# A change to a kernel

A Trainium2 kernel in raw Bass. Each change is traced through the code before it is run; then its result is given, and at the end why.

## The inputs

From the reference program:

~~~python
D_MODEL = 1024
BATCH = 1
SEQ = 512
DEPTH = 2
CHUNK = 64
N_A_LAYERS = DEPTH // 2
N_B_LAYERS = DEPTH - N_A_LAYERS
MLA_HEADS = 8
Q_LORA = 384
KV_LORA = 256
NOPE_DIM = 128
ROPE_DIM = 64
V_DIM = 128
ROPE_THETA = 10000.0
Q_BLOCK = 128
B_HEADS = 16
B_HEAD_DIM = 64
LEFT_CHUNKS = 8
BAND = (LEFT_CHUNKS + 1) * CHUNK
MAX_REL = 256
REL_TABLE = MAX_REL + CHUNK
D_FF = -(-8 * D_MODEL // (3 * 256)) * 256
EPS = 1e-6
DEPTH_2 = 1
N_HEADS = 8
HEAD_DIM = 64
N_KV_GROUPS = 2
HEADS_PER_GROUP = N_HEADS // N_KV_GROUPS
ATTN_WIDTH = N_HEADS * HEAD_DIM
KV_WIDTH = N_KV_GROUPS * HEAD_DIM
CMP_BLOCK = 32
CMP_STRIDE = 16
CMP_HIDDEN = 128
SEL_BLOCK = 64
SEL_TOP = 16
WINDOW = 512
Q_CHUNK = 64
FORCE_BONUS = 1.0e4
NEG_INF = -1.0e30
CONV_CH = 512
CONV_WIDTH = 31
FFN_DIM = 2816
FFN_CONV_WIDTH = 3
NORM_EPS = 1e-6
IN_SIZES = (ATTN_WIDTH, KV_WIDTH, KV_WIDTH, KV_WIDTH, KV_WIDTH, KV_WIDTH, KV_WIDTH,
            3 * N_HEADS, 2 * CONV_CH, 2 * D_MODEL)
N_IN = sum(IN_SIZES)
def setup_inputs(seed=0):
    out = dict(first_inputs(seed))
    for name, value in second_inputs(seed + 1).items():
        if name != "x":
            out[name + "_2"] = value
    return out
def setup_inputs(seed=0):
    import zlib
    import numpy as np
    out = dict(_drawn_inputs(seed))
    spreads = {}
    factors = {'norm1_g_2': 4.783,
     'cmp_pe_k_2': 8.0,
     'cmp_pe_v_2': 7.585,
     'cmp_k_w1_2': 5.377,
     'cmp_k_w2_2': 5.47,
     'conv_dw_b_2': 8.0,
     'conv_ln_g_2': 5.845,
     'conv_ln_b_2': 22.098,
     'norm2_g_2': 2.827,
     'ffn_dw_b_2': 7.447}
    for name, (base, spread) in spreads.items():
        noise = np.random.default_rng([zlib.crc32(name.encode()), seed]).standard_normal(out[name].shape)
        drawn = base * np.exp(spread * noise) if base else spread * noise
        out[name] = __import__('jax').numpy.asarray(drawn.astype(out[name].dtype))
    for name, factor in factors.items():
        out[name] = (out[name] * factor).astype(out[name].dtype)
    return out
~~~

## The kernel

This version passes the check below. Parts that the changes do not touch are left out, as marked.

~~~python
import numpy as np
import concourse.bass as bass
from concourse import mybir
from concourse.alu_op_type import AluOpType as ALU
F32 = mybir.dt.float32
F32R = mybir.dt.float32r
I32 = mybir.dt.int32
ACT = mybir.ActivationFunctionType
AX = mybir.AxisListType
P = 128
T = 512
D = 1024
KD = D // P
FF = 2816
KF = FF // P
QL, KVL = 384, 256
HEADS_A, NOPE, ROPE = 8, 128, 64
PAIRS_B = 8
PAIRS_C = 4
QT = T // P
# ... lines 21 to 27 left out
HUGE = 3.0e38
# ... lines 29 to 31 left out
    at = 0
# ... lines 33 to 44 left out
        for half in range(2):
# ... lines 46 to 93 left out
        for half in range(2):
# ... lines 95 to 109 left out
    at, where = 0, {}
# ... lines 111 to 122 left out
def shape_constants():
    c = np.zeros((P, N_CONST), np.float32)
    def put(name, a):
        at, n = CONST_AT[name]
# ... lines 127 to 140 left out
    half = ROPE // 2
# ... lines 142 to 145 left out
class Signal:
    def __init__(self, nc, name, unit=1):
        self.sem, self.unit, self.value, self.after, self.known = nc.alloc_semaphore(name), unit, 0, {}, False
    def done(self, *keys):
        self.value += self.unit
        for key in keys:
            self.after[key] = self.value
        return self.sem, self.unit
    def at(self, key):
        return self.sem, self.after[key] if self.known else 1
# ... lines 156 to 158 left out
    def wait_ge(self, sem, value):
        return self
    def then_inc(self, sem, value):
        return self
# ... lines 163 to 166 left out
def build(nc, x_in, pos_in, stream, gains_in, consts_in, rel_in, w1_in, out):
    n_units = weight_units(None)[0]
    KB = 1024
# ... lines 170 to 172 left out
    HH, HL = X + 16 * KB, X + 32 * KB
    WR = X + 48 * KB
    Y = WR + 24 * KB
    R = Y + 16 * KB
    C = R + 88 * KB
    x = sb("x", [P, KD, T], X)
    hh = sb("hh", [P, KD, T], HH, F32R)
    hl = sb("hl", [P, KD, T], HL, F32R)
# ... lines 181 to 203 left out
    h2h = sb("h2h", [P, KD, T], R2, F32R)
    h2l = sb("h2l", [P, KD, T], R2 + 16 * KB, F32R)
    R3 = R2 + 32 * KB
    qB = [sb(f"qB{b}", [P, T], R3 + 2 * KB * b) for b in range(2)]
    kB = [sb(f"kB{b}", [P, T], R3 + 4 * KB + 2 * KB * b) for b in range(2)]
    vB = [sb(f"vB{b}", [P, QT, P], R3 + 8 * KB + 2 * KB * b) for b in range(2)]
    probsB = [sb(f"probsB{j}", [P, 1280], R3 + 12 * KB + 5 * KB * j) for j in range(2)]
    PTB = [sb(f"PTB{h}", [P, 1280], Y + 5 * KB * h) for h in range(2)]
    vtmpB = sb("vtmpB", [P, T], Y + 10 * KB)
# ... lines 213 to 224 left out
    tmp = [sb(f"tmp{j}", [P, T], C + 2 * KB * j) for j in range(8)]
    rs = [sb(f"rs{j}", [P, T], C + 16 * KB + 2 * KB * ((j + 2) % 3)) for j in range(3)]
# ... lines 227 to 233 left out
    stat = sb("stat", [P, 64], C3)
# ... lines 235 to 243 left out
    bank = [nc.alloc_psum_tensor(f"bank{j}", [P, T], F32) for j in range(8)]
    def cc(name, a=0, n=None):
        o, w = CONST_AT[name]
        return cst[:, o + a:o + a + (w if n is None else n)]
    def gg(name, k=0, n=1):
        return gn[:, GAIN_AT[name][0] + k:GAIN_AT[name][0] + k + n]
    ident, ones = cc("ident"), cc("ones")
# ... lines 251 to 259 left out
    proj, summed = Signal(nc, "projected"), Signal(nc, "summed")
    scored, turned, mixed = Signal(nc, "scored"), Signal(nc, "transposed"), Signal(nc, "mixed")
    high, squared, expd = Signal(nc, "high_part"), Signal(nc, "squared"), Signal(nc, "exponent")
    spread, made = Signal(nc, "transposed_copied"), Signal(nc, "function_applied")
    evicted, low, stats = Signal(nc, "evicted"), Signal(nc, "low_part"), Signal(nc, "statistic")
    normed, joined, formed = Signal(nc, "normalised"), Signal(nc, "joined"), Signal(nc, "vector_formed")
    every = raw_in + x_got + bias_got + w1_got + [
# ... lines 267 to 277 stand in the diff
            slot.append(slot[last_in[j]] if j in last_in else
                        (sb(f"own_hi{u}", [P, 1024], at, F32R), sb(f"own_lo{u}", [P, 1024], at + 4 * KB, F32R)))
        else:
            j = min((0, 1), key=lambda i: last_in.get(i, -1))
            slot.append((whi[j], wlo[j]))
        before.append(last_in.get(j))
# ... lines 284 to 296 stand in the diff
        for u in range(2, n_units):
            e.wait_ge(*w_lo.at(u - 2))
            e.dma_start(raw[u % 2][:, :], stream[u, :, :]).then_inc(*raw_in[u % 2].done(u))
    def round_unit(e):
        u = turn["act"]
        turn["act"] += 1
        if u >= n_units:
            return
        e.wait_ge(*raw_in[u % 2].at(u))
        if before[u] is not None:
            e.wait_ge(*proj.at(("unit", before[u])))
        own_slot_free(e, u)
        e.activation(slot[u][0][:, :], raw[u % 2][:, :], ACT.Copy).then_inc(*w_hi.done(u))
# ... lines 310 to 314 left out
    def next_unit(e):
        u = turn["pe"]
        turn["pe"] += 1
        e.wait_ge(*w_lo.at(u))
        return u
    def product(e, u, blk, o, h, l, first, last):
        wh, wl = (w[:, blk * P:(blk + 1) * P] for w in slot[u])
        e.matmul(o, wh, h, start=first, stop=False)
        e.matmul(o, wh, l, start=False, stop=False)
        return e.matmul(o, wl, h, start=False, stop=last)
    def project(e, bk, hb, lb, key, ks=KD):
        u = next_unit(e)
        for k in range(ks):
            mm = product(e, u, k, bank[bk][:, :], hb[:, k, :], lb[:, k, :], k == 0, k == ks - 1)
        mm.then_inc(*proj.done(key, ("unit", u)))
# ... lines 330 to 342 left out
    def dve_min(e, n, t, pb, st, bias, scale):
        b, c = SPOT[t]
        e.tensor_tensor_reduce(out=pb[:, PO[t]:PO[t] + W(t)], in0=bank[b][:, c:c + W(t)], in1=bias[:, T - W(t):T],
                               scale=-scale, scalar=HUGE, op0=ALU.add, op1=ALU.min,
# ... lines 347 to 361 left out
    def dve_normalise(e, n, pb, st, gate=None):
# ... lines 363 to 398 left out
    def pe_token_major(e, n, src, banks=(5, 6)):
# ... lines 400 to 411 left out
    def dve_scale(e, bk, r, dst, key):
        e.tensor_tensor(dst, bank[bk][:, :], r[:, :], ALU.mult).then_inc(*evicted.done(key))
    def act_square(e, dst, src, key):
        e.activation(dst[:, :], src, ACT.Square).then_inc(*squared.done(key))
# ... lines 416 to 444 left out
        elif n in (2, 9):
            op = e.tensor_scalar(kk_[:, :], ang[:, :], float(1.0 / TWO_PI), 0.0 if n == 2 else 0.25, ALU.mult, ALU.add)
        elif n in (3, 10):
            op = e.tensor_scalar(kk_[:, :], kk_[:, :], MAGIC, None, ALU.add)
        elif n in (4, 11):
            op = e.tensor_scalar(kk_[:, :], kk_[:, :], -MAGIC, None, ALU.add)
        elif n in (5, 12):
            op = e.scalar_tensor_tensor(rr[:, :], kk_[:, :], -c1, ang[:, :], ALU.mult, ALU.add)
        elif n in (6, 13):
            op = e.scalar_tensor_tensor(rr[:, :], kk_[:, :], -c2, rr[:, :], ALU.mult, ALU.add)
        elif n in (7, 14):
# ... lines 456 to 557 left out
    SCALE_A = float(NOPE + ROPE) ** -0.5
# ... lines 559 to 592 left out
    def mla_values_pe(e, p, i):
        src = (vtmpB, tmp[7])[i]
# ... lines 595 to 619 left out
    SPOT_A = {(0, 0): (0, 0), (0, 2): (0, P), (0, 1): (4, 0), (0, 3): (1, 0),
              (1, 0): (2, 0), (1, 2): (2, P), (1, 1): (6, 0), (1, 3): (3, 0)}
    def mla_scores_pe(e, p):
        b = p % 2
        e.wait_ge(*formed.at(("rope", p)))
        for part, rotary in enumerate((((0, 0), (1, 0), (0, 2), (1, 2)), ((0, 1), (1, 1), (0, 3), (1, 3)))):
# ... lines 626 to 630 left out
            for h, t in rotary:
                bk, c = SPOT_A[h, t]
# ... lines 633 to 636 left out
            for h, t in sorted(rotary, key=lambda ht: (ht[1] == 3, ht)):
                bk, c = SPOT_A[h, t]
                e.matmul(bank[bk][:, c:c + W(t)], qn[b][h][:, t * P:(t + 1) * P], kn[b][h][:, 0:W(t)],
                         start=False, stop=True, skip_group_check=True).then_inc(*scored.done((("A", p), h, t)))
    def mla_mins_dve(e, p):
# ... lines 642 to 645 left out
        for h, t in ((0, 0), (0, 2), (1, 0), (1, 2), (0, 1), (1, 1), (0, 3), (1, 3)):
            if p and (h, t) == (0, 1):
                mla_out_dve(e, p - 1, 1)
            bk, c = SPOT_A[h, t]
            st, pb = 16 * h, probsA[h]
            e.wait_ge(*scored.at((("A", p), h, t if t else 2)))
            e.tensor_tensor_reduce(out=pb[:, PO[t]:PO[t] + W(t)], in0=bank[bk][:, c:c + W(t)], in1=maskA[:, T - W(t):T],
                                   scale=-SCALE_A, scalar=HUGE, op0=ALU.add, op1=ALU.min,
# ... lines 654 to 663 left out
    def mla_transposes_pe(e, p, h):
        if h == 0:
            e.wait_ge(*stats.at(((("A", p), 1), "min", 3)))
        for i, parts in enumerate(TURNED):
            if (h, i) == (1, 2):
                e.wait_ge(*spread.at((("A", p), 0, 2)))
            for k, c in parts:
                bk = (2 * h, 2 * h + 1, 4)[i]
# ... lines 672 to 677 left out
        for i, (at, w) in enumerate(((0, 512), (512, 512), (1024, 256))):
# ... lines 679 to 750 left out
    def mla_dve(e):
# ... lines 752 to 764 left out
        for p in range(NA):
# ... lines 766 to 773 left out
            if more:
                mla_evict_dve(e, p + 1, "qr")
                mla_evict_dve(e, p + 1, "k0")
                mla_evict_dve(e, p + 1, "k1")
                rope_dve(e, ("rope", p + 1), tmp[6], qr[(p + 1) % 2])
                mla_evict_dve(e, p + 1, "v0")
# ... lines 780 to 788 stand in the diff
                          stop=last and t == QT - 1, skip_group_check=True)
        return mm
    def spread_tokens_pe(e, bk, key, col):
        e.wait_ge(*stats.at((key, "tokens")))
        for t in range(QT):
# ... lines 794 to 817 stand in the diff
        e.wait_ge(*summed.at((key, "tokens")))
        e.activation(stat[:, 12:16], bank[7][:, 0:QT], ACT.Sqrt, scale=1.0 / D, bias=cc("eps"))\
            .then_inc(*made.done((key, "root")))
    def token_root_dve(e, key):
        e.wait_ge(*made.at((key, "root")))
        e.reciprocal(stat[:, 12:16], stat[:, 12:16]).then_inc(*stats.done((key, "tokens")))
    def out_pe(e, key):
        e.wait_ge(*low.at(("A", NA - 1, 1) if key == "oA" else ("B", PAIRS_B - 1)))
        for m in range(KD):
# ... lines 827 to 880 stand in the diff
        e.activation(stat[:, 16:20], bank[6][:, 0:QT], ACT.Sqrt, scale=1.0 / D, bias=cc("eps"))\
            .then_inc(*made.done((key, "root")))
        round_unit(e)
        e.wait_ge(*summed.at((key, "inverse")))
        e.activation(rs[0][:, :], bank[6][:, :], ACT.Copy).then_inc(*made.done((key, "inv")))
        if both:
            round_unit(e)
    def join_tile(e, key, post, k):
        tb = 2 + k % 4
        e.tensor_tensor(tmp[tb][:, :], y[:, k, :], bank[7][:, :], ALU.mult).then_inc(*formed.done((key, "scaled", k)))
# ... lines 891 to 897 stand in the diff
            if k + 1 < KD:
                join_tile(e, key, post, k + 1)
            dve_low(e, hl[:, k, :], x[:, k, :], gg(gain, k), hh[:, k, :], (key, k))
# ... lines 901 to 925 stand in the diff
                u = next_unit(e)
                if (half, kk) == (0, 0):
                    e.wait_ge(*low.at((key, KF - 2)))
                if (half, kk) == (0, KF // 2 - 1):
                    e.wait_ge(*low.at((key, KF - 1)))
                end = kk == KF // 2 - 1
                for r, m in ([(r, m) for m in range(4) for r in range(2)] if end
                             else [(r, m) for r in range(2) for m in (2, 3, 0, 1)]):
                    if kk == 0 and r == 0 and half == 0:
                        e.wait_ge(*evicted.at((key, ("gate", "up")[m % 2], KF - 1 if m < 2 else KF - 2)))
                    mm = product(e, u, 4 * r + m, bank[4 * half + m][:, :], fh[:, 2 * kk + r, :], fl[:, 2 * kk + r, :],
                                 kk == 0 and r == 0, end and r == 1)
                    if end and r == 1:
                        mm.then_inc(*(proj.done((key, "down", 4 * half + m), ("unit", u)) if m == 3
# ... lines 940 to 954 stand in the diff
                        e.wait_ge(*formed.at((key, "product", j - 1)))
                    e.activation(bank[4 + r][:, :], tmp[2 + r][:, :], ACT.Identity, scale=gg("fdw", (r * KF + j) * 3 + 2),
                                 bias=gg("fdwb", r * KF + j)).then_inc(*made.done((key, part, j)))
                e.wait_ge(*formed.at((key, "gate", j)))
            else:
                if j >= 2:
                    round_unit(e)
                e.wait_ge(*evicted.at((key, "gate", j)))
            g = tmp[4 if conv else 2]
            e.activation(g[:, :], (bank[4] if conv else g)[:, :], ACT.Silu).then_inc(*made.done((key, "silu", j)))
# ... lines 965 to 971 stand in the diff
            for m in range(4):
# ... lines 973 to 986 stand in the diff
            for r, part in enumerate(("gate", "up")):
                e.wait_ge(*proj.at((key, part, j)))
                if j and not conv:
                    e.wait_ge(*(low.at((key, j - 1)) if r else formed.at((key, "product", j - 1))))
                if j and conv:
                    e.wait_ge(*formed.at((key, part, j - 1)))
                dve_scale(e, 7 if (r, j) == (0, 2) else b0 + r, rs[0], tmp[2 + r][:, :], (key, part, j))
                if conv:
                    u, acc = tmp[2 + r], bank[4 + r]
                    e.wait_ge(*made.at((key, part, j)))
                    e.scalar_tensor_tensor(acc[:, 1:T], u[:, 0:T - 1], gg("fdw", (r * KF + j) * 3 + 1), acc[:, 1:T],
                                           ALU.mult, ALU.add).then_inc(*formed.done((key, part, j, 1)))
                    e.wait_ge(*formed.at((key, part, j, 1)))
                    e.scalar_tensor_tensor(acc[:, 2:T], u[:, 0:T - 2], gg("fdw", (r * KF + j) * 3), acc[:, 2:T],
                                           ALU.mult, ALU.add).then_inc(*formed.done((key, part, j)))
            g, u = (tmp[4], tmp[5]) if conv else (tmp[2], tmp[3])
            e.wait_ge(*made.at((key, "silu", j)))
            if conv:
                e.wait_ge(*formed.at((key, "up", j)))
            else:
                e.wait_ge(*evicted.at((key, "up", j)))
            e.tensor_tensor(u[:, :], (bank[5] if conv else u)[:, :], g[:, :], ALU.mult).then_inc(*formed.done((key, "product", j)))
            e.wait_ge(*formed.at((key, "product", j)))
            e.tensor_scalar(fh[:, j, :], u[:, :], 1.0, None, ALU.mult).then_inc(*formed.done((key, "high", j)))
            e.wait_ge(*formed.at((key, "high", j)))
            e.tensor_tensor(fl[:, j, :], u[:, :], fh[:, j, :].bitcast(F32), ALU.subtract).then_inc(*low.done((key, j)))
# ... lines 1013 to 1027 stand in the diff
    TURNED = (((0, 0),), ((1, 0), (3, 384)), ((2, 0),))
    TURNED_IN = ((0, 1, 4), (2, 3, 7))
    PT_AT = {0: 0, 1: 512, 3: 896, 2: 1024}
    def pair_scores_pe(e, n, qf, kf):
        for t in ORDER:
            for h in range(2):
                bk, c = PAIR_SPOT[h, t]
                r = slice(64 * h, 64 * h + 64)
                e.matmul(bank[bk][:, c:c + W(t)], qf[r, t * P:(t + 1) * P], kf[r, 0:W(t)], start=True, stop=True)\
                    .then_inc(*scored.done((n, h, bk)))
    def pair_mins_dve(e, n, h, pb, bias, scale):
        st = 16 * h
        for t in ORDER:
            bk, c = PAIR_SPOT[h, t]
            e.wait_ge(*scored.at((n, h, bk)))
            e.tensor_tensor_reduce(out=pb[:, PO[t]:PO[t] + W(t)], in0=bank[bk][:, c:c + W(t)], in1=bias[:, T - W(t):T],
                                   scale=-scale, scalar=HUGE, op0=ALU.add, op1=ALU.min,
                                   accum_out=stat[:, st + t:st + t + 1]).then_inc(*stats.done(((n, h), "min", t)))
    def pair_transposes_pe(e, n, probs):
        e.wait_ge(*stats.at(((n, 1), "min", ORDER[-1])))
        for h in range(2):
            for i, parts in enumerate(TURNED):
                for k, c in parts:
                    bk = TURNED_IN[h][i]
# ... lines 1052 to 1056 left out
    def pair_spread_act(e, n, PTs):
        for h in range(2):
            for i, (at, w) in enumerate(((0, 512), (512, 512), (1024, 256))):
                e.wait_ge(*turned.at((n, h, i)))
                e.activation(PTs[h][:, at:at + w], bank[TURNED_IN[h][i]][:, 0:w], ACT.Copy).then_inc(*spread.done((n, h, i)))
    def pair_times_v_pe(e, n, vf, PTs, first=True, last=True):
        e.wait_ge(*spread.at((n, 1, 2)))
        for k in range(QT):
            for h in range(2):
                mm = e.matmul(bank[7][64 * h:64 * h + 64, k * P:T], vf(k, h), PTs[h][:, PT_AT[k]:PT_AT[k] + T - k * P],
                              start=first and k == 0, stop=last and k == QT - 1, skip_group_check=True)
        mm.then_inc(*mixed.done(n))
    SCALE_B = 64.0 ** -0.5
    def load_bias(e, p, h):
        if p:
            e.wait_ge(*stats.at(((("B", p - 1), h), "min", 3)))
        elif h == 0:
            e.wait_ge(*bias_put.at(0))
        e.dma_start(biasB[h][:, :], bias_dram[2 * p + h, :, :]).then_inc(*bias_got[h].done(p))
# ... lines 1076 to 1086 stand in the diff
        e.tensor_scalar(corner, corner, 0.0, MASKED, ALU.mult, ALU.add).then_inc(*formed.done(("B", p, h, "mask")))
        e.wait_ge(*formed.at(("B", p, h, "mask")))
        if p:
# ... lines 1090 to 1118 stand in the diff
            if p:
                e.wait_ge(*low.at(("B", p - 1)))
            pair_transposes_pe(e, ("B", p), probsB)
            if more:
                e.wait_ge(*spread.at(("vB", p + 1)))
                project(e, 5, h2h, h2l, ("qB", p + 1))
            pair_times_v_pe(e, ("B", p), lambda k, h: vB[p % 2][:, k, 64 * h:64 * h + 64], PTB)
    def b_act(e):
        b_first_act(e)
        for p in range(PAIRS_B):
            more = p + 1 < PAIRS_B
            for h in range(2):
                if p:
                    e.wait_ge(*stats.at((((("B", p - 1), h)), "inv")))
# ... lines 1133 to 1145 left out
    def b_dve(e):
        b_first_dve(e)
        for p in range(PAIRS_B):
# ... lines 1149 to 1151 left out
            if more:
                e.wait_ge(*proj.at(("vB", p + 1)))
                if p == 0:
                    e.wait_ge(*turned.at(("vB", 0)))
                dve_scale(e, 5, rs[0], vtmpB[:, :], ("vB", p + 1))
            dve_normalise(e, (("B", p), 0), probsB[0], 0)
            dve_normalise(e, (("B", p), 1), probsB[1], 16)
            if more:
                e.wait_ge(*proj.at(("kB", p + 1)))
                dve_scale(e, 6, rs[0], kB[nb][:, :], ("kB", p + 1))
                e.wait_ge(*proj.at(("qB", p + 1)))
                dve_scale(e, 5, rs[0], qB[nb][:, :], ("qB", p + 1))
            e.wait_ge(*mixed.at(("B", p)))
            e.tensor_scalar(oh[:, p, :], bank[7][:, :], 1.0, None, ALU.mult).then_inc(*formed.done(("B", p, "high")))
# ... lines 1166 to 1172 stand in the diff
                project(e, 0, hh, hl, ("za", c))
                e.wait_ge(*evicted.at(("zg", c - 1)))
                project(e, 1, hh, hl, ("zg", c))
            for j in range(3):
                if (c, j) == (0, 0):
                    continue
                if (c, j) > (0, 1):
                    e.wait_ge(*evicted.at(("gate", 3 * c + j - 2 if j == 2 else 3 * c + j - (1 if j == 0 else 3))))
                if (c, j) == (0, 1):
                    project_and_root_pe(e, 2 + j % 2, hh, hl, ("gate", 3 * c + j), "j3")
                else:
                    project(e, 2 + j % 2, hh, hl, ("gate", 3 * c + j))
# ... lines 1185 to 1226 left out
        mm.then_inc(*mixed.done(("cmp", s)))
    def compress_act(e, s):
        e.wait_ge(*evicted.at(("pe", s)))
        e.activation(hid[s][:, 0:2 * N_CMP], bank[2][:, 0:2 * N_CMP], ACT.Gelu_apprx_tanh, bias=stat[:, 60 + s:61 + s])\
            .then_inc(*made.done(("hid", s)))
    def compress_dve(e, s):
# ... lines 1233 to 1240 stand in the diff
            if c:
                round_unit(e)
                round_unit(e)
            e.wait_ge(*evicted.at(("zg", c)))
            e.activation(tmp[3][:, :], tmp[3][:, :], ACT.Sigmoid).then_inc(*made.done(("zg", c)))
            for j in range(3):
# ... lines 1247 to 1281 left out
    def branch_act(e, br):
# ... lines 1283 to 1286 left out
        e.activation(kd[br][1][0:64, :], kd[br][1][64:128, :], ACT.Copy).then_inc(*made.done(("kd", br, 1)))
        round_unit(e)
        act_token_major(e, ("vC", br), vC[br])
    def branch_dve(e, br):
        e.wait_ge(*proj.at(("kd", br)))
        for g in range(2):
            r = slice(64 * g, 64 * g + 64)
            e.tensor_tensor(kd[br][g][r, :], bank[0][r, :], rs[0][r, :], ALU.mult).then_inc(*evicted.done(("kd", br, g)))
        e.wait_ge(*proj.at(("vC", br)))
        e.wait_ge(*turned.at(("vC", 0)) if br else made.at(("kp", 1, 3)))
        dve_scale(e, 1, rs[0], tmp[6][:, :], ("vC", br))
    def gate_act(e, i):
        e.wait_ge(*evicted.at(("gate", i)))
        e.activation(gsig[:, i, :], gsig[:, i, :], ACT.Sigmoid).then_inc(*made.done(("gate", i)))
    def gate_dve(e, i, bk):
# ... lines 1302 to 1310 stand in the diff
            zp = zpad[c % 2]
            e.wait_ge(*proj.at(("za", c)))
# ... lines 1313 to 1318 stand in the diff
            e.tensor_scalar(bank[6][:, :], zp[:, 0:T], gg("dw", c * TAPS), gg("dwb", c), ALU.mult, ALU.add)\
                .then_inc(*formed.done(("tap", c, 0)))
            e.tensor_scalar(bank[7][:, :], zp[:, 1:1 + T], gg("dw", c * TAPS + 1), None, ALU.mult)\
# ... lines 1322 to 1328 stand in the diff
                    e.scalar_tensor_tensor(tmp[4][:, :] if tap == TAPS - 1 else s, zp[:, tap:tap + T],
                                           gg("dw", c * TAPS + tap), s, ALU.mult, ALU.add).then_inc(*formed.done(("tap", c, tap)))
                    tap += 1
            e.wait_ge(*formed.at(("tap", c, TAPS - 1)))
            e.tensor_tensor(zc[:, c, :], tmp[4][:, :], bank[7][:, :], ALU.add).then_inc(*formed.done(("conv", c)))
        e.wait_ge(*formed.at(("conv", 3)))
        for s in range(2):
            e.wait_ge(*proj.at(("cmp", s)))
            dve_scale(e, s, rs[0], tmp[5 + s][:, :], ("cmp", s))
        e.wait_ge(*summed.at(("zc", 3)))
        e.tensor_scalar(rs[1][:, :], bank[7][:, :], -1.0 / CONV_C, None, ALU.mult).then_inc(*stats.done("centre"))
        e.wait_ge(*stats.at("centre"))
        for c in range(4):
            e.tensor_tensor(zc[:, c, :], zc[:, c, :], rs[1][:, :], ALU.add).then_inc(*formed.done(("centred", c)))
# ... lines 1343 to 1349 left out
            e.tensor_tensor(zc[:, c, :], zc[:, c, :], rs[2][:, :], ALU.mult).then_inc(*formed.done(("unit", c)))
# ... lines 1351 to 1398 left out
    def c_normalise_dve(e, n):
# ... lines 1400 to 1402 left out
        gate = gtok[:, :, 3 * h + 1 + br:3 * h + 2 + br].rearrange("p t a -> p (t a)")
# ... lines 1404 to 1418 left out
    def compressed_front_dve(e, p):
# ... lines 1420 to 1441 left out
        gate = gtok[:, :, 6 * p:6 * p + 6].rearrange("p t (e b) -> p t e b", b=3)[:, :, :, 0]
# ... lines 1443 to 1555 left out
                e.tensor_tensor(ol[:, p, :], bank[7][:, :], oh[:, p, :].bitcast(F32), ALU.subtract).then_inc(*low.done(("C", p)))
    mh = sb("merged_hi", [P, KD, T], Y, F32R)
    ml = sb("merged_lo", [P, KD, T], R + 64 * KB, F32R)
    def merge_pe(e):
        for m in range(KD):
# ... lines 1561 to 1568 left out
            mm.then_inc(*proj.done(("conv_br", m)))
            for k in range(4):
                mm = product(e, u, k, bank[ba][:, :], oh[:, k, :], ol[:, k, :], k == 0, k == 3)
            mm.then_inc(*proj.done(("attn_br", m), ("unit", u)))
        for m in range(KD):
            u = next_unit(e)
            if m < 2:
                e.wait_ge(*evicted.at(("conv_br", 6)))
            else:
                e.wait_ge(*joined.at(("x2", m - 2)))
            for k in range(KD):
                if m == 0:
# ... lines 1581 to 1589 stand in the diff
            e.wait_ge(*formed.at(("merge", m)))
# ... lines 1591 to 1606 stand in the diff
            e.wait_ge(*proj.at(("attn_br", m)))
            if m == 0:
                e.wait_ge(*made.at(("gate", 15)))
            e.tensor_tensor(tmp[ta][:, :], bank[ba][:, :], gsig[:, m, :], ALU.mult).then_inc(*evicted.done(("attn_br", m)))
            e.tensor_tensor(tmp[tb][:, :], bank[bb][:, :], gsig[:, 8 + m, :], ALU.mult).then_inc(*evicted.done(("conv_br", m)))
            e.wait_ge(*evicted.at(("conv_br", m)))
            e.tensor_tensor(tmp[ta][:, :], tmp[ta][:, :], tmp[tb][:, :], ALU.add).then_inc(*formed.done(("merge", m)))
            e.wait_ge(*high.at(("merge", m)))
            e.tensor_tensor(ml[:, m, :], tmp[ta][:, :], mh[:, m, :].bitcast(F32), ALU.subtract).then_inc(*low.done(("merge", m)))
        for m in range(KD):
            e.wait_ge(*proj.at(("x", m)))
# ... lines 1618 to 1625 stand in the diff
        e.wait_ge(*summed.at((("F2", "down"), "inverse")))
        for k in range(KD):
            e.scalar_tensor_tensor(y[:, k, :], x[:, k, :], gg("final", k), bank[7][:, :], ALU.mult, ALU.mult)\
                .then_inc(*joined.done(("out", k)))
    def final_act(e):
        for k in range(KD):
            e.wait_ge(*joined.at(("out", k)))
# ... lines 1633 to 1643 left out
    def tensor_program(e):
# ... lines 1645 to 1647 left out
        join_pe(e, "j0", ((2, ("F0", "gate", 0), False), (3, ("F0", "up", 0), False), (0, ("F0", "gate", 1), False),
                          (1, ("F0", "up", 1), False)))
        ffn_pe(e, "F0", False)
        b_pe(e)
        out_pe(e, "oB")
        join_pe(e, "j2", ((2, ("F1", "gate", 0), False), (3, ("F1", "up", 0), False), (0, ("F1", "gate", 1), False),
                          (1, ("F1", "up", 1), False)))
        ffn_pe(e, "F1", False)
        c_pe(e)
        merge_pe(e)
        ffn_pe(e, "F2", True)
    def scalar_program(e):
# ... lines 1660 to 1670 stand in the diff
        ffn_act(e, "F2", True)
        final_act(e)
    def vector_program(e):
# ... lines 1674 to 1684 stand in the diff
        ffn_dve(e, "F2", True)
        final_dve(e)
    def begin():
        turn.clear()
        turn.update(pe=0, act=0, turn_pe=0, turn_act=0)
# ... lines 1690 to 1755 left out
~~~

## The check

Each version is built for the chip and then run in the instruction-level simulator with its race detector on. The run must end, and the outputs must be finite and agree with the reference within bounds. A version can fail by a data race, a semaphore race, a deadlock, NaN or inf, wrong values, a read of memory that it has not written, or a refusal by the build. The simulator fills memory that was never written with NaN and refuses most reads of bytes that still belong to an earlier tile. The race detector takes semaphore waits and drains, with what follows from them, as order. Queue order serves between TensorE's matmuls and transposes, except in the row-tile case below; on another engine it does not order a compute instruction's write after an earlier compute instruction's read, whatever the distance. It also counts as data races, when nothing orders them, two engines on one PSUM bank and 32-partition quadrant, reads included; two matmuls from different row tiles of one tiling mode into one bank and quadrant; and two Pool instructions in which different Q7 cores both read or both write the same 16 partitions, the cores being counted from each operand's start partition. A wait on an engine's compute instruction covers its earlier compute instructions. Most reads of SBUF or PSUM bytes last written under another tensor's name are refused, padding included.

## Change 1, to the kernel above

~~~diff
--- before.py
+++ after.py
@@ -267,11 +267,11 @@
         gains_got, consts_got, pos_got, mask_got, rel_got, rel_put, bias_put, out_put, w_hi, w_lo, proj, summed, scored,
         turned, mixed, high, squared, expd, spread, made, evicted, low, stats, normed, joined, formed]
     turn = {}
-    FIRST = {"F0": 26, "B": 92, "F1": 124, "C": 190, "F2": 241}
-    OWN_AT = {"F0": (72, 80, 64), "B": (0, 8, 16), "F1": (48, 56, 36), "C": (0, 8, 16), "F2": (48, 56, 36)}
+    FIRST = {"F0": 26, "B": 92, "F1": 124, "C": 190}
+    OWN_AT = {"F0": (72, 80, 64), "B": (0, 8, 16), "F1": (48, 56, 36), "C": (0, 8, 16)}
     slot, before, last_in = [], [], {}
     for u in range(n_units):
-        own = [(n, i) for n in FIRST for i, d in enumerate(((-4, 0), (-3, 1), (4,))) if u - FIRST[n] in d]
+        own = [(n, i) for n in FIRST for i, d in enumerate(((-4, 0), (-3, 1), (3,))) if u - FIRST[n] in d]
         if own:
             j = own[0]
             at = R + KB * OWN_AT[j[0]][j[1]]
@@ -284,13 +284,11 @@
         last_in[j] = u
     def own_slot_free(e, u):
         for n, b in FIRST.items():
-            i = {-4: 1, -3: 3, 4: 5}.get(u - b)
+            i = {-4: 1, -3: 3, 3: 5}.get(u - b)
             if i is not None and n in ("B", "C"):
                 e.wait_ge(*proj.at(("unit", b - 11 + i)))
             elif i is not None and n == "F1":
                 e.wait_ge(*proj.at(("qB", PAIRS_B - 1)))
-            elif i is not None and n == "F2":
-                e.wait_ge(*evicted.at(("conv_br", KD - 1)))
             elif i == 5:
                 e.wait_ge(*high.at(("A", NA - 1, 1)))
     def load_units(e):
@@ -780,9 +778,9 @@
                 mla_evict_dve(e, p + 1, "v1")
             mla_out_dve(e, p, 0)
         mla_out_dve(e, NA - 1, 1)
-    def fill_clock(e, n):
+    def fill_clock(e, n, bk):
         for _ in range(n):
-            e.matmul(bank[5][:, 0:P], ones, ident, start=True, stop=True)
+            e.matmul(bank[bk][:, 0:P], ones, ident, start=True, stop=True)
     def token_sums_pe(e, bk, src, first, last):
         for t in range(QT):
             mm = e.matmul(bank[bk][:, t:t + 1], src[:, t * P:(t + 1) * P], ones[:, 0:1], start=first and t == 0,
@@ -794,24 +792,24 @@
             mm = e.matmul(bank[bk][:, t * P:(t + 1) * P], stat[:, col + t:col + t + 1].to_broadcast([P, P]), ident,
                           start=True, stop=True)
         mm.then_inc(*summed.done((key, "inverse")))
-    def add_square(e, key, m):
+    def add_square(e, key, m, through):
         e.wait_ge(*squared.at((key, m)))
         if m > 1:
             e.wait_ge(*formed.at((key, "sq", m - 1)))
-        e.tensor_tensor(tmp[7][:, :], tmp[7][:, :], tmp[m % 2][:, :], ALU.add).then_inc(*formed.done((key, "sq", m)))
-    def square_tile(e, key, m, src):
-        if m >= 3:
-            e.wait_ge(*formed.at((key, "sq", m - 2)))
-        act_square(e, tmp[m % 2] if m else tmp[7], src, (key, m))
-    def token_root_pe(e, key):
-        fill_clock(e, 2)
+        e.tensor_tensor(tmp[7][:, :], tmp[7][:, :], through[m % len(through)][:, :], ALU.add).then_inc(*formed.done((key, "sq", m)))
+    def square_tile(e, key, m, src, through):
+        if m > len(through):
+            e.wait_ge(*formed.at((key, "sq", m - len(through))))
+        act_square(e, through[m % len(through)] if m else tmp[7], src, (key, m))
+    def token_root_pe(e, key, spare):
+        fill_clock(e, 2, spare)
         e.wait_ge(*formed.at((key, "sq", KD - 2)))
         token_sums_pe(e, 7, tmp[7], True, False)
         e.wait_ge(*squared.at((key, KD - 1)))
-        token_sums_pe(e, 7, tmp[(KD - 1) % 2], False, True).then_inc(*summed.done((key, "tokens")))
-        fill_clock(e, 2)
+        token_sums_pe(e, 7, tmp[0], False, True).then_inc(*summed.done((key, "tokens")))
+        fill_clock(e, 2, spare)
         spread_tokens_pe(e, 7, key, 12)
-        fill_clock(e, 10)
+        fill_clock(e, 10, spare)
     def root_table_act(e, key):
         e.activation(stat[:, 28:29], cc("eps"), ACT.Sqrt).then_inc(*made.done((key, "table")))
     def token_root_act(e, key):
@@ -827,54 +825,71 @@
             if m >= 2:
                 e.wait_ge(*evicted.at((key, m - 2)))
             project(e, m % 2, oh, ol, (key, m))
-        token_root_pe(e, key)
+        token_root_pe(e, key, 6)
     def out_act(e, key):
         for m in range(KD - 1):
             round_unit(e)
-            if m in (1, 2):
+            if m in (1, 2, 3):
                 round_unit(e)
             e.wait_ge(*evicted.at((key, m)))
-            square_tile(e, key, m, y[:, m, :])
+            square_tile(e, key, m, y[:, m, :], bank[2:4])
             if m == KD - 3:
                 root_table_act(e, key)
         e.wait_ge(*proj.at((key, KD - 1)))
-        square_tile(e, key, KD - 1, bank[(KD - 1) % 2][:, :])
+        act_square(e, tmp[0], bank[(KD - 1) % 2][:, :], (key, KD - 1))
+        round_unit(e)
         token_root_act(e, key)
-        round_unit(e)
     def out_dve(e, key):
         for m in range(KD):
+            if m == KD - 1:
+                add_square(e, key, m - 1, bank[2:4])
             e.wait_ge(*(squared.at((key, m)) if m == KD - 1 else proj.at((key, m))))
             e.tensor_copy(y[:, m, :], bank[m % 2][:, :]).then_inc(*evicted.done((key, m)))
-            if m >= 2:
-                add_square(e, key, m - 1)
+            if 2 <= m < KD - 1:
+                add_square(e, key, m - 1, bank[2:4])
         token_root_dve(e, key)
     def join_pe(e, key, outs):
         us = [next_unit(e) for _ in outs]
+        def of_high(k, i):
+            bk, out_key, second = outs[i]
+            wh, wl = (w[:, k * P:(k + 1) * P] for w in slot[us[i]])
+            h = h2h if second else hh
+            e.wait_ge(*high.at((key, "second", k) if second else (key, k)))
+            e.matmul(bank[bk][:, :], wh, h[:, k, :], start=k == 0, stop=False)
+            e.matmul(bank[bk][:, :], wl, h[:, k, :], start=False, stop=False)
+        def of_low(k, i):
+            bk, out_key, second = outs[i]
+            e.wait_ge(*low.at((key, "second", k) if second else (key, k)))
+            mm = e.matmul(bank[bk][:, :], slot[us[i]][0][:, k * P:(k + 1) * P], (h2l if second else hl)[:, k, :],
+                          start=False, stop=k == KD - 1)
+            if k == KD - 1:
+                mm.then_inc(*proj.done(out_key, ("unit", us[i])))
         for k in range(KD):
-            for i, (u, (bk, out_key, second)) in enumerate(zip(us, outs)):
-                e.wait_ge(*low.at((key, "second", k) if second else (key, k)))
-                h, l = (h2h, h2l) if second else (hh, hl)
-                mm = product(e, u, k, bank[bk][:, :], h[:, k, :], l[:, k, :], k == 0, k == KD - 1)
-                if k == KD - 1:
-                    mm.then_inc(*proj.done(out_key, ("unit", u)))
+            for i in range(len(outs)):
+                of_high(k, i)
+            if k < KD - 1:
+                for i in range(len(outs)):
+                    of_low(k, i)
+        of_low(KD - 1, 2)
+        of_low(KD - 1, 3)
         e.wait_ge(*formed.at((key, "sq", KD - 1)))
         token_sums_pe(e, 6, tmp[7], True, True).then_inc(*summed.done((key, KD - 1)))
+        of_low(KD - 1, 0)
+        of_low(KD - 1, 1)
     def project_and_root_pe(e, bk, hb, lb, out_key, key):
         u = next_unit(e)
         for k in range(KD):
-            if k == 3:
+            if k == 1:
                 spread_tokens_pe(e, 6, key, 16)
             mm = product(e, u, k, bank[bk][:, :], hb[:, k, :], lb[:, k, :], k == 0, k == KD - 1)
         mm.then_inc(*proj.done(out_key, ("unit", u)))
-    def join_act(e, key, gain, second=None, both=True):
+    def join_act(e, key, gain, through, second=None, both=True):
         for k in range(KD):
             e.wait_ge(*joined.at((key, k)))
             e.activation(hh[:, k, :], x[:, k, :], ACT.Copy, scale=gg(gain, k)).then_inc(*high.done((key, k)))
-            square_tile(e, key, k, x[:, k, :])
+            square_tile(e, key, k, x[:, k, :], through)
             if second:
                 e.activation(h2h[:, k, :], x[:, k, :], ACT.Copy, scale=gg(second, k)).then_inc(*high.done((key, "second", k)))
-            if k == 2:
-                round_unit(e)
         join_root_act(e, key, both)
     def join_root_act(e, key, both=True):
         e.wait_ge(*summed.at((key, KD - 1)))
@@ -891,7 +906,7 @@
         e.wait_ge(*formed.at((key, "scaled", k)))
         e.scalar_tensor_tensor(x[:, k, :], tmp[tb][:, :], gg(post, k), x[:, k, :], ALU.mult, ALU.add)\
             .then_inc(*joined.done((key, k)))
-    def join_dve(e, key, before, post, gain, second=None):
+    def join_dve(e, key, before, post, gain, through, second=None):
         e.wait_ge(*summed.at((before, "inverse")))
         join_tile(e, key, post, 0)
         for k in range(KD):
@@ -901,25 +916,27 @@
             if second:
                 dve_low(e, h2l[:, k, :], x[:, k, :], gg(second, k), h2h[:, k, :], (key, "second", k))
             if k >= 2:
-                add_square(e, key, k - 1)
-        add_square(e, key, KD - 1)
+                add_square(e, key, k - 1, through)
+        add_square(e, key, KD - 1, through)
         join_root_dve(e, key)
     def join_root_dve(e, key):
         e.wait_ge(*made.at((key, "root")))
         e.reciprocal(stat[:, 16:20], stat[:, 16:20]).then_inc(*stats.done((key, "tokens")))
         e.wait_ge(*made.at((key, "inv")))
-    JOIN = {"F0": "j0", "F1": "j2", "F2": "x2"}
+    JOIN = {"F0": "j0", "F1": "j2"}
     def ffn_pe(e, key, conv):
         for j in range(KF):
             b0 = 2 - 2 * (j % 2)
-            if j < 2:
+            if j < (1 if conv else 2):
                 continue
-            if j == 2:
+            if j == 2 and not conv:
                 project_and_root_pe(e, 7, hh, hl, (key, "gate", j), JOIN[key])
             else:
-                e.wait_ge(*evicted.at((key, "gate", j - 2)))
+                if j >= 2:
+                    e.wait_ge(*evicted.at((key, "gate", j - 2)))
                 project(e, b0, hh, hl, (key, "gate", j))
-            e.wait_ge(*evicted.at((key, "up", j - 2)))
+            if j >= 2:
+                e.wait_ge(*evicted.at((key, "up", j - 2)))
             project(e, b0 + 1, hh, hl, (key, "up", j))
         for half in range(2):
             for kk in range(KF // 2):
@@ -940,15 +957,15 @@
                                       else proj.done((key, "down", 4 * half + m))))
                 if not end:
                     mm.then_inc(*proj.done(("unit", u)))
-        e.wait_ge(*evicted.at((key, "down", 5)))
-        token_root_pe(e, (key, "down"))
+        e.wait_ge(*evicted.at((key, "down", 0)))
+        token_root_pe(e, (key, "down"), 0)
     def ffn_act(e, key, conv):
         for j in range(KF):
-            if j >= 3:
+            if j >= (1 if conv else 3):
                 round_unit(e)
             if conv:
                 for r, part in enumerate(("gate", "up")):
-                    if r and j >= 2:
+                    if r:
                         round_unit(e)
                     e.wait_ge(*evicted.at((key, part, j)))
                     if j:
@@ -965,7 +982,7 @@
         for half in range(2):
             for kk in range(KF // 2 - half):
                 round_unit(e)
-                if half and kk in (4, 5) and not conv:
+                if half and kk in (4, 5, 6) and not conv:
                     round_unit(e)
             if half:
                 root_table_act(e, (key, "down"))
@@ -973,14 +990,14 @@
                 mi = 4 * half + m
                 if mi < KD - 1:
                     e.wait_ge(*evicted.at((key, "down", mi)))
-                    square_tile(e, (key, "down"), mi, (x if conv else y)[:, mi, :])
+                    square_tile(e, (key, "down"), mi, (x if conv else y)[:, mi, :], bank)
         if conv:
             e.wait_ge(*evicted.at((key, "down", KD - 1)))
         else:
             e.wait_ge(*proj.at((key, "down", KD - 1)))
-        square_tile(e, (key, "down"), KD - 1, x[:, KD - 1, :] if conv else bank[KD - 1][:, :])
+        act_square(e, tmp[0], x[:, KD - 1, :] if conv else bank[KD - 1][:, :], ((key, "down"), KD - 1))
+        round_unit(e)
         token_root_act(e, (key, "down"))
-        round_unit(e)
     def ffn_dve(e, key, conv):
         for j in range(KF):
             b0 = 2 - 2 * (j % 2)
@@ -1013,15 +1030,17 @@
         for half in range(2):
             for m in range(4):
                 mi = 4 * half + m
+                if mi == KD - 1:
+                    add_square(e, (key, "down"), mi - 1, bank)
                 e.wait_ge(*(squared.at(((key, "down"), mi)) if mi == KD - 1 and not conv else proj.at((key, "down", mi))))
                 if conv:
                     e.tensor_tensor(x[:, mi, :], bank[mi][:, :], x[:, mi, :], ALU.add).then_inc(*evicted.done((key, "down", mi)))
                 else:
                     e.tensor_copy(y[:, mi, :], bank[mi][:, :]).then_inc(*evicted.done((key, "down", mi)))
-                if mi >= 2 and m:
-                    add_square(e, (key, "down"), mi - 1)
+                if 2 <= mi < KD - 1 and m:
+                    add_square(e, (key, "down"), mi - 1, bank)
             if half == 0:
-                add_square(e, (key, "down"), 3)
+                add_square(e, (key, "down"), 3, bank)
         token_root_dve(e, (key, "down"))
     PAIR_SPOT = {(0, 0): (0, 0), (0, 2): (0, P), (0, 1): (4, 0), (0, 3): (1, 0),
                  (1, 0): (2, 0), (1, 2): (2, P), (1, 1): (6, 0), (1, 3): (3, 0)}
@@ -1076,11 +1095,11 @@
     def b_values_pe(e, p):
         e.wait_ge(*evicted.at(("vB", p)))
         for t in range(QT):
-            mm = e.transpose(bank[5][:, t * P:(t + 1) * P], vtmpB[:, t * P:(t + 1) * P], ident)
+            mm = e.transpose(bank[5 if p else 7][:, t * P:(t + 1) * P], vtmpB[:, t * P:(t + 1) * P], ident)
         mm.then_inc(*turned.done(("vB", p)))
     def b_values_act(e, p):
         e.wait_ge(*turned.at(("vB", p)))
-        e.activation(vB[p % 2][:, :, :], bank[5][:, :].rearrange("p (k c) -> p k c", c=P), ACT.Copy).then_inc(*spread.done(("vB", p)))
+        e.activation(vB[p % 2][:, :, :], bank[5 if p else 7][:, :].rearrange("p (k c) -> p k c", c=P), ACT.Copy).then_inc(*spread.done(("vB", p)))
     def b_mins_dve(e, p, h):
         e.wait_ge(*bias_got[h].at(p))
         corner = biasB[h][0:CHUNK, T - CHUNK:T]
@@ -1090,29 +1109,29 @@
             e.wait_ge(*turned.at((("B", p - 1), h, 2)))
         pair_mins_dve(e, ("B", p), h, probsB[h], biasB[h], SCALE_B)
     def b_first_pe(e):
-        join_pe(e, "j1", ((5, ("vB", 0), False), (0, ("kB", 0), False), (1, ("qB", 0), True)))
+        join_pe(e, "j1", ((3, ("vB", 0), False), (0, ("kB", 0), False), (1, ("qB", 0), True), (5, ("vB", 1), False)))
         spread_tokens_pe(e, 6, "j1", 16)
     def b_first_act(e):
-        join_act(e, "j1", "kvsrc", "pre1", False)
+        join_act(e, "j1", "kvsrc", (bank[2], bank[4]), "pre1", False)
         load_bias(e, 0, 0)
         load_bias(e, 0, 1)
         b_values_act(e, 0)
     def b_first_dve(e):
-        join_dve(e, "j1", ("F0", "down"), "fpost0", "kvsrc", "pre1")
+        join_dve(e, "j1", ("F0", "down"), "fpost0", "kvsrc", (bank[2], bank[4]), "pre1")
         dve_scale(e, 1, rs[0], qB[0][:, :], ("qB", 0))
         dve_scale(e, 0, rs[0], kB[0][:, :], ("kB", 0))
-        dve_scale(e, 5, rs[0], vtmpB[:, :], ("vB", 0))
+        dve_scale(e, 3, rs[0], vtmpB[:, :], ("vB", 0))
     def b_pe(e):
         b_first_pe(e)
         for p in range(PAIRS_B):
             more = p + 1 < PAIRS_B
-            e.wait_ge(*evicted.at(("qB", p) if p else ("kB", 0)))
+            e.wait_ge(*evicted.at(("qB", p) if p else ("vB", 0)))
             pair_scores_pe(e, ("B", p), qB[p % 2], kB[p % 2])
             if more:
                 if p == 0:
                     b_values_pe(e, 0)
-                    e.wait_ge(*spread.at(("vB", 0)))
-                project(e, 5, hh, hl, ("vB", p + 1))
+                else:
+                    project(e, 5, hh, hl, ("vB", p + 1))
                 e.wait_ge(*stats.at(((("B", p), 1), "min", 1)))
                 project(e, 6, hh, hl, ("kB", p + 1))
                 b_values_pe(e, p + 1)
@@ -1166,7 +1185,7 @@
             e.wait_ge(*formed.at(("B", p, "high")))
             e.tensor_tensor(ol[:, p, :], bank[7][:, :], oh[:, p, :].bitcast(F32), ALU.subtract).then_inc(*low.done(("B", p)))
     def c_first_pe(e):
-        join_pe(e, "j3", ((4, "g", False), (0, ("za", 0), False), (1, ("zg", 0), False), (2, ("gate", 0), False)))
+        join_pe(e, "j3", ((5, "g", False), (0, ("za", 0), False), (1, ("zg", 0), False), (2, ("gate", 0), False)))
         for c in range(4):
             if c:
                 e.wait_ge(*evicted.at(("za", c - 1)))
@@ -1233,8 +1252,8 @@
         e.wait_ge(*mixed.at(("cmp", s)))
         e.tensor_copy(stat[:, 60 + s:61 + s], bank[2][:, 64:65]).then_inc(*evicted.done(("pe", s)))
     def c_first_act(e):
-        join_act(e, "j3", "norm1")
-        e.wait_ge(*proj.at(("unit", FIRST["C"] + 4)))
+        join_act(e, "j3", "norm1", bank[3:5])
+        e.wait_ge(*proj.at(("unit", FIRST["C"] + 1)))
         for s in range(2):
             e.dma_start(w1[s][:, :, :], w1_in[s]).then_inc(*w1_got[s].done(0))
         for c in range(4):
@@ -1302,9 +1321,9 @@
         e.wait_ge(*proj.at(("gate", i)))
         e.tensor_tensor(gsig[:, i, :], bank[bk][:, :], rs[0][:, :], ALU.mult).then_inc(*evicted.done(("gate", i)))
     def c_first_dve(e):
-        join_dve(e, "j3", ("F1", "down"), "fpost1", "norm1")
+        join_dve(e, "j3", ("F1", "down"), "fpost1", "norm1", bank[3:5])
         e.wait_ge(*proj.at("g"))
-        dve_scale(e, 4, rs[0], tmp[7][:, :], "g")
+        dve_scale(e, 5, rs[0], tmp[7][:, :], "g")
         for j in range(2):
             e.memset(zpad[j][:, 0:TAPS - 1], 0.0).then_inc(*formed.done(("zero", j)))
         for c in range(4):
@@ -1313,6 +1332,8 @@
             dve_scale(e, 0, rs[0], tmp[2][:, :], ("za", c))
             e.wait_ge(*proj.at(("zg", c)))
             dve_scale(e, 1, rs[0], tmp[3][:, :], ("zg", c))
+            if c == 0:
+                gate_dve(e, 0, 2)
             e.wait_ge(*made.at(("zg", c)))
             e.tensor_tensor(zp[:, TAPS - 1:TAPS - 1 + T], tmp[2][:, :], tmp[3][:, :], ALU.mult).then_inc(*formed.done(("z", c)))
             e.wait_ge(*formed.at(("z", c)))
@@ -1322,7 +1343,8 @@
                 .then_inc(*formed.done(("tap", c, 1)))
             tap = 2
             for j in range(3):
-                gate_dve(e, 3 * c + j, 2 + j % 2)
+                if c or j:
+                    gate_dve(e, 3 * c + j, 2 + j % 2)
                 for _ in range((9, 10, 10)[j]):
                     s = bank[6 + tap % 2][:, :]
                     e.wait_ge(*formed.at(("tap", c, tap - 2)))
@@ -1581,9 +1603,14 @@
                     e.wait_ge(*low.at(("merge", k)))
                 mm = product(e, u, k, bank[m % 2][:, :], mh[:, k, :], ml[:, k, :], k == 0, k == KD - 1)
             mm.then_inc(*proj.done(("x", m), ("unit", u)))
-        e.wait_ge(*joined.at(("x2", KD - 1)))
-        join_pe(e, "x2", ((2, ("F2", "gate", 0), False), (3, ("F2", "up", 0), False), (0, ("F2", "gate", 1), False),
-                          (1, ("F2", "up", 1), False)))
+        u = next_unit(e)
+        for k in range(KD):
+            e.wait_ge(*low.at(("x2", k)))
+            mm = product(e, u, k, bank[2][:, :], hh[:, k, :], hl[:, k, :], k == 0, k == KD - 1)
+        mm.then_inc(*proj.done(("F2", "gate", 0), ("unit", u)))
+        e.wait_ge(*formed.at(("x2", "sq", KD - 1)))
+        token_sums_pe(e, 6, tmp[7], True, True).then_inc(*summed.done(("x2", KD - 1)))
+        project_and_root_pe(e, 3, hh, hl, ("F2", "up", 0), "x2")
     def merge_act(e):
         for m in range(KD):
             round_unit(e)
@@ -1591,16 +1618,11 @@
             e.activation(mh[:, m, :], tmp[2 + m % 2][:, :], ACT.Copy).then_inc(*high.done(("merge", m)))
         root_table_act(e, "x2")
         for m in range(KD):
-            if m < KD - 1:
-                round_unit(e)
-            if m in (1, 2):
-                round_unit(e)
+            round_unit(e)
             e.wait_ge(*joined.at(("x2", m)))
             e.activation(hh[:, m, :], x[:, m, :], ACT.Copy, scale=gg("norm2", m)).then_inc(*high.done(("x2", m)))
-            square_tile(e, "x2", m, x[:, m, :])
-        round_unit(e)
-        round_unit(e)
-        join_root_act(e, "x2")
+            square_tile(e, "x2", m, x[:, m, :], bank[4:6])
+        join_root_act(e, "x2", False)
     def merge_dve(e):
         for m in range(KD):
             ba, bb, ta, tb = 2 * (m % 2), 2 * (m % 2) + 1, 2 + m % 2, 4 + m % 2
@@ -1618,8 +1640,8 @@
             e.tensor_tensor(x[:, m, :], bank[m % 2][:, :], x[:, m, :], ALU.add).then_inc(*joined.done(("x2", m)))
             dve_low(e, hl[:, m, :], x[:, m, :], gg("norm2", m), hh[:, m, :], ("x2", m))
             if m >= 2:
-                add_square(e, "x2", m - 1)
-        add_square(e, "x2", KD - 1)
+                add_square(e, "x2", m - 1, bank[4:6])
+        add_square(e, "x2", KD - 1, bank[4:6])
         join_root_dve(e, "x2")
     out_v = out.rearrange("(k p) t -> p k t", p=P)
     def final_dve(e):
@@ -1660,11 +1682,11 @@
         latents_act(e)
         mla_act(e)
         out_act(e, "oA")
-        join_act(e, "j0", "fpre0")
+        join_act(e, "j0", "fpre0", bank[4:6])
         ffn_act(e, "F0", False)
         b_act(e)
         out_act(e, "oB")
-        join_act(e, "j2", "fpre1")
+        join_act(e, "j2", "fpre1", bank[4:6])
         ffn_act(e, "F1", False)
         c_act(e)
         merge_act(e)
@@ -1674,11 +1696,11 @@
         latents_dve(e)
         mla_dve(e)
         out_dve(e, "oA")
-        join_dve(e, "j0", "oA", "post0", "fpre0")
+        join_dve(e, "j0", "oA", "post0", "fpre0", bank[4:6])
         ffn_dve(e, "F0", False)
         b_dve(e)
         out_dve(e, "oB")
-        join_dve(e, "j2", "oB", "post1", "fpre1")
+        join_dve(e, "j2", "oB", "post1", "fpre1", bank[4:6])
         ffn_dve(e, "F1", False)
         c_dve(e)
         merge_dve(e)
~~~

### Trace

Step 1. Hunks in order.
- FIRST/OWN_AT: F2's own slots go; the third own slot moves from offset 4 to 3. `own_slot_free` follows.
- `fill_clock`: its bank becomes a parameter.
- `add_square`/`square_tile`: squares for m >= 1 pass through given tiles, now PSUM banks; m = 0 stays in tmp[7].
- `token_root_pe`: spare bank parameter; the last square is read from tmp[0].
- `out_*`: squares through banks 2 and 3, rounds moved, the add of square 6 moved before the last copy.
- `join_*`: high products split from low; finishing order 2, 3, sums, 0, 1; the k == 2 round is gone.
- `ffn_*`: wait `evicted down 0` instead of 5, fill bank 0, squares through `bank`, the add of square 6 moved, conv rounds changed.
- B: vB0 in bank 3, vB1 joins as a fourth output, first transposes in bank 7.
- C: g in bank 5, w1 waits on unit 191, gate 0 is evicted earlier.
- merge: gate 0 alone, then up 0 with the root; rounds changed.

Step 2. Do the rounding counts still lead the PE? `out_act`: 7+2+1 = 10 before, 7+3+1 = 11 now; join loses one, so the total stays equal. F0/F1 down: 11+10+2+1 = 24 before, 25 now, again against the lost join round. F2: merge second loop with root was 13 and is 9; conv j loop was 19+20 = 39 and is 21+22 = 43. Both total 52.

Step 3. Can a round wait on a unit not yet able to run? Around F0 the slots are 26 own0, 27 own1, 28 normal, 29 own2, 30 normal. Unit 30 reuses 25's slot, and 25 is the last oA projection. The round placed after `e.wait_ge(*proj.at((key, KD - 1)))` fits that. Unit 31 waits for 28, which `of_low(KD - 1, 2)` finishes before the token sums. Around B, own slots 88, 89, 95 wait on units 82, 84, 86, all rounded earlier. No cycle appears. The absolute round at which oA starts lies in omitted lines.

Step 4. The w1 load waits on `FIRST["C"] + 1` = 191. Does that cover units 192 and 193? `join_pe` ends with `of_low(KD - 1, 0)` and `of_low(KD - 1, 1)`, after outputs 2 and 3. Unit 191 therefore has the largest `proj` value of the four, and TensorE matmuls complete in program order. Covered.

Step 5. Are the new square operands legal? ACT writes fp32 into PSUM, and VectorE reads tmp[7] from SBUF and one bank. The Trainium skill's PSUM page allows one PSUM tensor input for a VectorE instruction. tmp[0] as a matmul operand is SBUF. Legal.

Step 6. `out_*` by hand. Projections alternate banks 0 and 1, squares 1 to 6 alternate 3 and 2. m = 3 reuses bank 3 after `m > len(through)`, waiting on sq 1. The last square reads bank 1 and writes tmp[0]. `token_root_pe` then writes bank 7, and fills bank 6. The final copy reads bank 1, so moving the add of square 6 before that copy leaves bank 7 untouched here.

Step 7. The same move in the down projection. The output of mi = 7 lies in `bank[4 * half + m]` = bank 7. Its readers are ACT, `act_square(e, tmp[0], ... bank[KD - 1][:, :], ...)`, and DVE, `e.tensor_copy(y[:, mi, :], bank[mi][:, :])`, the latter behind `squared (down, 7)`. What keeps the PE's token sums out of bank 7 until both finish?

PE order after the last product: `e.wait_ge(*evicted.at((key, "down", 0)))`, two fills in bank 0, `e.wait_ge(*formed.at((key, "sq", KD - 2)))`, then `token_sums_pe(e, 7, tmp[7], True, False)`. The body of `token_sums_pe` is printed and has no wait. `squared (down, 7)` is waited on only after that first set of four matmuls, and `evicted (down, 7)` is not waited on at all.

Step 8. What does sq 6 imply on DVE, before and after? Old loop at mi = 7: wait squared 7, copy bank 7, then `add_square(e, (key, "down"), mi - 1)`, which signals sq 6. Its completion covered the copy, and through the copy's wait, ACT's square. The new loop has `if mi == KD - 1: add_square(e, (key, "down"), mi - 1, bank)` before the wait and copy. sq 6 now needs only squared 6 and sq 5. The cover is gone.

Run for F0: DVE copies bank 6, ACT squares y[:, 6] into bank 6, DVE adds it and signals sq 6. ACT's next instruction squares bank 7, while DVE waits for squared 7 and only then copies bank 7. The PE, released by sq 6, writes columns 0 to 3 of bank 7 with `start=True`. No semaphore path connects the copy or the square of bank 7 to that write. The Trainium skill's PSUM page says a TensorE write and a ScalarE or VectorE read in one bank and quadrant at once is a collision; here the sums also overwrite columns still to be copied.

Step 9. Does another PE wait supply the order? `evicted down 0` precedes down 7's copy by seven copies. The waits for bank reuse concern gate/up results, and the last product is PE's own. The wait in `spread_tokens_pe` on the token statistics comes later. Nothing closes the question: it is a fault.

Step 10. F1 repeats it. In F2 DVE's `tensor_tensor(x[:, mi, :], bank[mi][:, :], ...)` also follows sq 6, and the PE sum into bank 7 is equally unordered with it.

Step 11. Remaining places. j0/j2: outputs in 2, 3, 0, 1, squares in 4 and 5, sums in 6, the earlier inverse in 7; separate. j1: outputs 3, 0, 1, 5, squares 2 and 4. j3: outputs 5, 0, 1, 2, squares 3 and 4. Both are disjoint. Gate 0 of C is evicted once, by `if c == 0` and `if c or j`. Bank 7 for B's first transposes follows `evicted vB 0`, after the join's reads.

Step 12. No cycle or illegal operand shows in the printed lines. The bank 7 conflict needs no rare schedule: the copy is not covered on any path, and sq 6 comes before it on DVE's own queue. The first meeting is F0's down projection; wrong values would be only a consequence. The forecast is a data race there.

Verdict before the run: it fails with a data race (chance of passing: 5 in 100).

### Result

The version failed with a data race.

~~~text
PsumBankConflict: PSUM bank conflict (core 0): PE WRITE(bank7) and the earlier DVE READ(bank7) both use PSUM bank 7, partitions 0-31, and nothing orders them: the earlier instruction is DVE instruction #372 and engine PE is only synchronized with DVE instructions through #371.
Prior Instruction I-14435 : DVE TensorCopy wait:S[squared]>=37 out=[dt.float32@y_58_set+3584:[[4096, 128], [1, 512]]] in=[dt.float32@bank7_set:[[512, 128], [1, 512]]]  update:S[evicted]++1
Current Instruction I-4180 :  PE Matmult wait:S[vector_formed]>=107 out=[dt.float32@bank7_set:[[512, 128], [1, 1]]] in=[dt.float32@cst_134_set+128:[[1155, 128], [1, 1]], dt.float32@tmp7_130_set:[[512, 128], [1, 128]]] start_tensor_calc=True stop_tensor_calc=False tile_size=(128, 128) tile_position=(0, 0) 
~~~

## Trying a fix

Steps 7 and 8: DVE #372, `wait:S[squared]>=37`, `y`+3584, is tile 7's copy; PE's `S[vector_formed]>=107` covers DVE through #371 only. The sums need that eviction. Separately, F2 gate 2 now lands in bank 2, while `ffn_dve` still reads bank 7; both are mended.

~~~diff
--- before.py
+++ after.py
@@ -802,7 +802,9 @@
             e.wait_ge(*formed.at((key, "sq", m - len(through))))
         act_square(e, through[m % len(through)] if m else tmp[7], src, (key, m))
-    def token_root_pe(e, key, spare):
+    def token_root_pe(e, key, spare, taken=None):
         fill_clock(e, 2, spare)
         e.wait_ge(*formed.at((key, "sq", KD - 2)))
+        if taken is not None:
+            e.wait_ge(*evicted.at(taken))
         token_sums_pe(e, 7, tmp[7], True, False)
         e.wait_ge(*squared.at((key, KD - 1)))
@@ -959,5 +961,5 @@
                     mm.then_inc(*proj.done(("unit", u)))
         e.wait_ge(*evicted.at((key, "down", 0)))
-        token_root_pe(e, (key, "down"), 0)
+        token_root_pe(e, (key, "down"), 0, (key, "down", KD - 1))
     def ffn_act(e, key, conv):
         for j in range(KF):
@@ -1008,5 +1010,5 @@
                 if j and conv:
                     e.wait_ge(*formed.at((key, part, j - 1)))
-                dve_scale(e, 7 if (r, j) == (0, 2) else b0 + r, rs[0], tmp[2 + r][:, :], (key, part, j))
+                dve_scale(e, 7 if (r, j) == (0, 2) and not conv else b0 + r, rs[0], tmp[2 + r][:, :], (key, part, j))
                 if conv:
                     u, acc = tmp[2 + r], bank[4 + r]
~~~

The eviction wait covers DVE's read of bank 7 and, through `squared`, ACT's read in F0 and F1; neither needs the waiting sums, so no cycle arises. The early add and bank 0 fills stay. F2's gate 2 is read where PE writes it. The first stop likely came in F0, so B, F1, C and F2 may still hide a race or a rounding deadlock resting on left-out lines. Chance of passing: 77 in 100.

The patched version passed the check.

The pass confirms that tile 7's eviction before the sums orders bank 7, and that the patched version builds and agrees with the reference; on a chip it was not run. The patch cures the fault and gives up the overlap of the first token sums with that copy. The `and not conv` line was not run alone; that F2 needs it is read from the code. Putting the add back behind the copy would also restore the order of bank 7, by taking back that move of change 1; this was not run. The forecast's rounding worry was a guess at left-out lines.

## Why change 1 failed

Two engines on one PSUM bank and quadrant need order between them: the message applies this rule, and the Trainium skill's PSUM page gives it. Before change 1 the add of square 6 stood after the copy of output 7, so sq 6 covered that copy and, through its `squared` wait, ACT's square of bank 7. The page reports a hardware error and wrong read data for a collision, so a chip is exposed too (not run).

The second fault breaks another rule: a consumer has to read the bank its producer writes. With conv, `ffn_pe` projects gate 2 into `b0` = 2 - 2 * (2 % 2) = 2, while the failing version's `dve_scale` read bank 7. Order alone would not have mended that. The failing run stopped at the bank conflict, so it did not show this fault.

The trace in hindsight. The forecast was right, by the right cause: steps 7 and 8 decided it. False: step 12, "wrong values would be only a consequence". A second, independent fault stands in F2, in the bank from which `ffn_dve` reads gate 2, and the trace never tested that line. Step 8 is imprecise on one point: `start=first and t == 0` sets `start` on only the first of the four matmuls. The result confirms step 9: no other wait orders the copy. Step 3 rested partly on left-out lines.

To carry over. When an instruction that signals a semaphore moves ahead of another access on its engine, recheck every wait that relied on that signal to cover the access; when the bank of a result changes for one mode, check the bank its consumer reads in that mode.
